# A change to a kernel

A Trainium2 kernel in raw Bass. Each change is traced through the code before it is run; then its result is given, and at the end why.

## The inputs

From the reference program:

~~~python
D_MODEL = 1024
BATCH = 1
SEQ = 1024
DEPTH = 2
CHUNK = 64
N_EVEN = (DEPTH + 1) // 2
N_ODD = DEPTH // 2
RMS_EPS = 1e-6
RWKV_WIDTH = D_MODEL // 2
RWKV_HEAD_DIM = 64
RWKV_HEADS = RWKV_WIDTH // RWKV_HEAD_DIM
RWKV_DECAY_RANK = 64
RWKV_A_RANK = 64
RWKV_GATE_RANK = 128
RWKV_COLS = 3 * RWKV_WIDTH + RWKV_DECAY_RANK + RWKV_A_RANK + RWKV_GATE_RANK
RWKV_GN_EPS = 64e-5
LRU_WIDTH = D_MODEL // 2
LRU_BLOCKS = 8
LRU_BLOCK_DIM = LRU_WIDTH // LRU_BLOCKS
CONV_WIDTH = 4
LRU_C = 8.0
LRU_COLS = 2 * LRU_WIDTH
AB_COLS = RWKV_COLS + LRU_COLS
AB_MIX_WIDTH = RWKV_WIDTH + LRU_WIDTH
HGRN_WIDTH = D_MODEL
HGRN_EXPAND = 128
HGRN_HEADS = HGRN_WIDTH // HGRN_EXPAND
HGRN_COLS = 4 * HGRN_WIDTH
N_GROUPS = 4
EXPERTS_PER_GROUP = 8
N_EXPERTS = N_GROUPS * EXPERTS_PER_GROUP
TOP_K = 2
EXPERT_FF = 512
ROUTE_BLOCK = 128
kernel_name = "hybrid_rwkv7_rglru_hgrn2_hmoe"
~~~

The reference program's inputs, by name, type and shape:

~~~text
x: float32 [1, 1024, 1024]
norm_mix: float32 [2, 1024]
norm_ffn: float32 [2, 1024]
norm_final: float32 [1024]
ab_w_in: float32 [1, 1024, 2816]
rw_mu: float32 [1, 1792]
rw_w0: float32 [1, 512]
rw_w2: float32 [1, 64, 512]
rw_a0: float32 [1, 512]
rw_a2: float32 [1, 64, 512]
rw_g2: float32 [1, 128, 512]
rw_k_k: float32 [1, 512]
rw_k_a: float32 [1, 512]
rw_r_k: float32 [1, 8, 64]
rw_ln_w: float32 [1, 512]
rw_ln_b: float32 [1, 512]
lru_conv_w: float32 [1, 4, 512]
lru_conv_b: float32 [1, 512]
lru_w_a: float32 [1, 8, 64, 64]
lru_b_a: float32 [1, 512]
lru_w_x: float32 [1, 8, 64, 64]
lru_b_x: float32 [1, 512]
lru_lambda: float32 [1, 512]
ab_w_out: float32 [1, 1024, 1024]
c_w_in: float32 [1, 1024, 4096]
c_lower_bound: float32 [2, 1024]
c_norm_w: float32 [1, 1024]
c_w_out: float32 [1, 1024, 1024]
moe_w_group: float32 [2, 1024, 4]
moe_b_group: float32 [2, 4]
moe_w_expert: float32 [2, 1024, 32]
moe_b_expert: float32 [2, 32]
moe_w_gate: float32 [2, 32, 1024, 512]
moe_w_up: float32 [2, 32, 1024, 512]
moe_w_down: float32 [2, 32, 512, 1024]
~~~

## The kernel

This version passes the check below. Parts that the changes do not touch are left out, as marked.

~~~python
from contextlib import ExitStack, contextmanager
import concourse.bass as bass
from concourse import mybir
F32 = mybir.dt.float32
F32R = mybir.dt.float32r
I32 = mybir.dt.int32
U32 = mybir.dt.uint32
ALU = mybir.AluOpType
ACT = mybir.ActivationFunctionType
AX = mybir.AxisListType
P = 128
D = 1024
S = 1024
KT = D // P
TT = S // P
# ... lines 16 to 20 left out
HD = 64
# ... lines 22 to 30 left out
NG, EPG, NE, FF = 4, 8, 32, 512
NOV = 2 * S // P
NBLK = NE + NOV
# ... lines 34 to 45 left out
def phase(nc, c):
    with ExitStack() as ctx:
        held, sems, tag = ExitStack(), [], nc.next_id()
        def sem(name, by_pool_dma=False):
            if by_pool_dma:
                return c.ctx.enter_context(nc.semaphore(f"{name}_{tag}"))
# ... lines 52 to 54 left out
        def sb(name, shape, dt=F32):
            return ctx.enter_context(nc.sbuf_tensor(f"{name}_{tag}", shape, dt))
# ... lines 57 to 62 left out
def bcast(ap, axis, n):
    ap = ap.unsqueeze(axis)
    shape = list(ap.shape)
    shape[axis] = n
    return ap.to_broadcast(shape)
# ... lines 68 to 70 left out
def mix_in(nc, c, a, proj, h_T, h_low, b):
# ... lines 72 to 87 left out
    with phase(nc, c) as (sem, sb):
# ... lines 89 to 127 left out
        with nc.Block() as block:
# ... lines 129 to 161 left out
            def _(pool):
                ch = Chain(pool, made)
                ch(pool.memset(c.ident[:], 1.0))
                ch(pool.affine_select(out=c.ident[:], in_=c.ident[:], pattern=[[-1, P]], compare_op=ALU.is_equal,
                                      fill=0.0, base=0, channel_multiplier=1))
# ... lines 167 to 179 left out
                for p in (0, HD):
                    def keep(view, pattern, base, mult=0):
                        ch(pool.affine_select(out=view, in_=view, pattern=pattern, compare_op=ALU.is_ge, fill=0.0,
                                              base=base, channel_multiplier=mult))
# ... lines 184 to 437 left out
            def _(dve):
# ... lines 439 to 447 left out
                def low(t):
                    dve.wait_ge(h_high_done, t + 1)
                    bk, tok = 4 + 2 * (t % 2), slice(t * P, (t + 1) * P)
                    dve.tensor_tensor(h_low[:, :, tok], ps[:, bk:bk + 2, :].rearrange("p b (k n) -> p (b k) n", k=4),
                                      h_T[:, :, tok].bitcast(F32), ALU.subtract).then_inc(h_low_done, 1)
                def weight_low(i):
                    dve.wait_ge(w_high, i + 1)
                    dve.tensor_tensor(wl[:, i % 2], wt[:], wh[:, i % 2].bitcast(F32), ALU.subtract).then_inc(w_low, 1)
# ... lines 456 to 507 left out
                def decay_sums(js):
# ... lines 509 to 517 left out
                    ch(dve.tensor_tensor(tmp[:, two], end[:, two], mid[:, two], ALU.subtract))
                    dve.tensor_tensor(tmp[:, two, 0:NCH - 1], tmp[:, two, 0:NCH - 1], mid[:, two, 1:NCH], ALU.add).then_inc(step_ready, 1)
                    for j in js:
                        ch(dve.tensor_tensor(chunked(B2[j]), chunked(B2[j]), bcast(mid[:, j, :], 2, HD), ALU.subtract))
                        dve.tensor_tensor(ab[:, j, :], B2[j], ab[:, j, :], ALU.subtract).then_inc(first_ready, 1)
# ... lines 523 to 592 left out
def rwkv_chunks(nc, c, a, proj, b):
# ... lines 594 to 596 left out
    NI = 2 * NPAIR
# ... lines 598 to 600 left out
    with phase(nc, c) as (sem, sb):
# ... lines 602 to 616 left out
        at = 0
        def part(n):
            nonlocal at
            at += n
            return early[:, at - n:at]
        LO = part(NLV * NI * HD).rearrange("p (l i n) -> p l i n", l=NLV, i=NI)
        LT, MT = (part(4 * NI * HD).rearrange("p (f i m n) -> p f i m n", f=2, i=NI, m=2) for _ in range(2))
        X = part(2 * NI * HD).rearrange("p (f i n) -> p f i n", f=2, i=NI)
# ... lines 625 to 650 left out
        with nc.Block() as block:
# ... lines 652 to 662 left out
            def _(pe):
# ... lines 664 to 725 left out
                def t1(f, lv):
# ... lines 727 to 729 left out
                    for g in range(2):
                        if lv:
                            pe.wait_ge(x_next, 2 * (NLV * f + lv) - 1 + g)
                        for j in range(NPAIR):
                            for h, q in halves:
                                n = g * NPAIR + j
                                last = pe.matmul(t1_at(g)[q, js(j)], LO[q, lv, n, :], X[q, f % 2, n, :], start=True, stop=True)
# ... lines 737 to 973 left out
            def _(dve):
                ch = Chain(dve, order)
                ident64 = b.ident64
                up = lambda lv: bcast(c.upper[:, lv, :], 1, NI)
                def x_start(f):
                    dve.wait_ge(low_out, f + 1)
                    ch(dve.tensor_tensor(X[:, f % 2], LW[:], bcast(c.lower_1, 1, NI), ALU.mult))
                    dve.tensor_tensor(X[:, f % 2], X[:, f % 2], bcast(ident64, 1, NI), ALU.add).then_inc(x_first, 1)
                def xt_start(f):
                    dve.wait_ge(lt_out, 2 * f + 2)
                    ch(dve.tensor_tensor(XT[:, f % 3], LT[:, f % 2, :, 0, :], up(0), ALU.mult))
                    dve.tensor_tensor(XT[:, f % 3], XT[:, f % 3], bcast(ident64, 1, NI), ALU.add)
                def level(f, lv):
                    dve.tensor_tensor(LO[:, lv], LT[:, f % 2, :, 0, :], up(lv + 1), ALU.mult).then_inc(lo_done, 1)
                def masks_r(f):
                    dve.tensor_tensor(RB[:, f % 2], LT[:, f % 2, :, 1, :], bcast(c.strict_incl[:, 1, :], 1, NI), ALU.mult).then_inc(masks_done, 1)
                    dve.wait_ge(mt_out, f + 1)
                    for m in range(2):
                        ins = dve.tensor_tensor(MK[:, f % 2, m], MT[:, f % 2, :, m, :], bcast(c.strict_incl[:, m, :], 1, NI), ALU.mult)
                    ins.then_inc(mk_done, 1)
                def x_add(f, lv):
                    for g in range(2):
                        dve.wait_ge(dx_done, 2 * (NLV * f + lv) + g + 1)
                        if lv < NLV - 1:
                            xg = of_group(X[:, f % 2], g)
# ... lines 999 to 1060 left out
                    if nxt:
                        xt_start(f + 1)
                        level(f + 1, 0)
                    else:
                        bonus_rows(6)
                        bonus_rows(7)
                    if seq:
                        state(f - 1, 1)
                state(NTURN - 1, 0)
                for u in range(len(units)):
                    finish(u)
def moe(nc, c, a, layer, y, w_out, next_gain, fetch=None, early=False, split=None, h_high=None, h_low=None, next_w=None, out=None):
    gain = a["norm_ffn"][layer]
    last_norm = h_high is None
    w_gate, w_up, w_down = a["moe_w_gate"][layer], a["moe_w_up"][layer], a["moe_w_down"][layer]
    NL = NG + NE
    GU, DN = FF * KT // D, FF // P
    NPC = 2 * GU + DN
    KP = KT // GU
    FAR = 8192.0
    with phase(nc, c) as (sem, sb):
        x_in, y_in, y_last = (sem(n, True) for n in ("x_in", "y_in", "y_last"))
        gain_in, par_in, made, squared, var_ready, std_ready, hn_ready, turned, copied_a, copied_v = (
            sem(n) for n in ("gain_in", "par_in", "made", "squared", "var_ready", "std_ready", "hn_ready", "turned",
                             "copied_a", "copied_v"))
        rows_in = [sem("rows_in0"), sem("rows_in1")]
        wo_high, wo_low, y_high, y_low, y_used, projected, added = (
            sem(n) for n in ("wo_high", "wo_low", "y_high", "y_low", "y_used", "projected", "added"))
        next_in, combined, next_squared, next_var, next_std, next_ready, next_turned, high_done, low_done, kept = (
            sem(n) for n in ("next_in", "combined", "next_squared", "next_var", "next_std", "next_ready", "next_turned",
                             "high_done", "low_done", "kept"))
        order, summed, group_shift, group_exp, pair_shift, pair_exp, picked, ranked, spread, placed, tables = (
            sem(n) for n in ("order", "summed", "group_shift", "group_exp", "pair_shift", "pair_exp", "picked", "ranked",
                             "spread", "placed", "tables"))
        scales, mixed = sem("scales"), sem("mixed")
        gate_up_dead, first_in, first_high, first_low = (sem(n) for n in ("gate_up_dead", "first_in", "first_high", "first_low"))
        x_ready, x_free, y_ready, y_free, y_all = (sem(n) for n in ("x_ready", "x_free", "y_ready", "y_free", "y_all"))
        raw_in = [sem(f"raw_in{p}") for p in range(NPC)]
        res_in = raw_in[0:TT]
        high_made, low_made, w_ready, w_free = sem("high_made"), sem("low_made"), sem("w_ready"), sem("w_free")
        x_turned, xh_made, xh_ready, xl_ready = sem("x_turned"), sem("xh_made"), sem("xh_ready"), sem("xl_ready")
        g_done, u_done, silu_ready, hid_ready = sem("g_done"), sem("u_done"), sem("silu_ready"), sem("hid_ready")
        hid_turned, hh_made, hh_ready, hl_ready = sem("hid_turned"), sem("hh_made"), sem("hh_ready"), sem("hl_ready")
        d_done, order_a, order_p, used = sem("d_done"), sem("order_a"), sem("order_p"), sem("used")
        ps = c.ps
        def lay(first, *rest):
            for tensors in rest:
                with ExitStack() as under:
                    for name, dt, shape in tensors:
                        at[name] = under.enter_context(nc.sbuf_tensor(f"{name}_moe{layer}", shape, dt))[:]
            for name, dt, shape in first:
                at[name] = sb(name, shape, dt)[:]
        at = {}
        f32 = lambda name, *shape: (name, F32, [P, *shape])
        f32r = lambda name, *shape: (name, F32R, [P, *shape])
        lay([f32r("w_high", NPC, D), f32r("w_low", NPC, D)],
            [f32("y_in_place", KT, S), f32r("wo_high", KT, D), f32r("wo_low", KT, D)],
            [f32("w_high_first", NPC, D), f32("w_low_first", 2 * GU, D),
             f32("prod", TT, EPG, NG), *(f32(n, TT, EPG) for n in ("e_logits", "e_rest", "e_hot1", "e_hot2")),
             f32("sel", 2, NE, TT), f32("rank_sel", 2, NE, TT),
             *(f32(n, NE, TT) for n in ("sel_both", "counts", "rank", "far")), f32("cmp_blocks", NE, EPG),
             *(f32(n, NE) for n in ("n_blocks", "over", "over_end", "jump")), *(f32(n, 2 * TT) for n in ("row_f", "block_f", "pos_f")),
             f32("cmp_over", NOV, NE), f32("over_expert", NOV), f32("turns_cmp", NOV // 2), f32("turns_f", 1),
             *(f32(n, NBLK) for n in ("no_row", "place_f", "second"))],
            [f32("out_rows", TT, D)])
        lay([f32("w_raw", NPC, D)],
            [f32("raw_first", 2 * GU, D), f32("hn", 2, D), f32("h_T", 2, KT, P)])
        lay([f32r("x_high", 2, KT, P), f32r("x_low", 2, KT, P)],
            [f32r("at_pos", 2 * TT, P), f32("reach", 2 * TT, NBLK + 1), f32r("at_block", 2 * TT, NBLK)],
            [f32("next_rows", 2, D), f32("square_out", D), *(f32(n, TT) for n in ("next_sums", "next_var", "next_std", "next_rstd"))])
        lay([f32("hidden", FF), f32r("hidden_high", DN, P), f32r("hidden_low", DN, P)],
            [f32("w_router", KT, NL), f32("b_router", NL), f32("tokens_before", P), f32("iota", P), f32("iota_128", EPG),
             f32("block_bounds", NBLK + 1), f32("expert_rows_at", NE), f32("restart", NE, TT), f32("place", 2, TT),
             *(f32(n, TT) for n in ("square_sums", "var", "std", "rstd")), f32("logits", TT, NL),
             *(f32(n, TT) for n in ("gmax", "gsum", "ggate", "m1", "m2", "rden", "first")),
             *(f32(n, TT, NG) for n in ("g_shift", "g_sel", "g_tmp"))])
        lay([f32("y_rows", D)], [f32("gain_rows", D)], [f32("next_gain", D)])
        lay([f32("x_rows", D)], [f32("row_scale", TT, P)])
        xg, scale_by = at["x_rows"], at["row_scale"]
        gate = sb("gate_of", [P, 2, TT])
        src_tok, dst_row = sb("token_of_row", [P, NBLK], I32), sb("place_of_row", [P, NBLK], I32)
        block_expert, n_turns = sb("block_expert", [P, NBLK], I32), sb("turns", [P, 2], I32)
        idx = sb("row_index", [P, 2], I32)
        raw, wh, wl, xh, xl = (at[n] for n in ("w_raw", "w_high", "w_low", "x_high", "x_low"))
        hid, hh, hl, yb = (at[n] for n in ("hidden", "hidden_high", "hidden_low", "y_rows"))
        wo_h, wo_l, hn, h_T, gb = (at[n] for n in ("wo_high", "wo_low", "hn", "h_T", "gain_rows"))
        w_rows = c.w_out_rows if early else raw
        if split is not None:
            wo_h, wo_l = split
        at_pos, reach, at_blk = at["at_pos"], at["reach"], at["at_block"]
        wr, bias, upper, it = (at[n] for n in ("w_router", "b_router", "tokens_before", "iota"))
        i128, bounds, e_rows, restart, place = (at[n] for n in ("iota_128", "block_bounds", "expert_rows_at", "restart", "place"))
        ss, var, std, rstd, lg = (at[n] for n in ("square_sums", "var", "std", "rstd", "logits"))
        col = {n: at[n] for n in ("gmax", "gsum", "ggate", "m1", "m2", "rden", "first")}
        gsh, gsel, gtmp = (at[n] for n in ("g_shift", "g_sel", "g_tmp"))
        prod, ex, ex2, oh1, oh2 = (at[n] for n in ("prod", "e_logits", "e_rest", "e_hot1", "e_hot2"))
        sel, both, incl, rank, far, rsel = (at[n] for n in ("sel", "sel_both", "counts", "rank", "far", "rank_sel"))
        cmp8, nblk, over, oend, jump = (at[n] for n in ("cmp_blocks", "n_blocks", "over", "over_end", "jump"))
        rowf, blkp1, pos = (at[n] for n in ("row_f", "block_f", "pos_f"))
        cmpo, ovf, tcmp, turnf = (at[n] for n in ("cmp_over", "over_expert", "turns_cmp", "turns_f"))
        none, dstf, second = (at[n] for n in ("no_row", "place_f", "second"))
        hn2, gb2, ss2, var2, std2, rstd2 = (at[n] for n in ("next_rows", "next_gain", "next_sums", "next_var", "next_std", "next_rstd"))
        if last_norm:
            hn2 = at["out_rows"]
        NB = TT if last_norm else 2
        summed_tiles = TT if last_norm else TT // 2
        def sum_bank(t):
            return 2 * (t % 4) if last_norm else 4 + 2 * (t % 2)
        B_P, B_TR, B_L, B_R, B_S, B_T = 0, 5, 4, 5, 6, 7
        B_X, B_G, B_U, B_H, B_Y = 0, 2, 3, 4, 6
        gate_up, down_p = range(2 * GU), range(2 * GU, NPC)
        N_MADE = 10
        def first_row(t):
            return KT - 1 if split is not None and t < 2 else 0
        def turns(eng):
            eng.wait_ge(tables, 1)
            return eng.value_load(n_turns[0:1, 0:1], min_val=NE // 2, max_val=NBLK // 2)
        with nc.Block() as block:
            @block.sync
            def _(sp):
                def expert(b):
                    return sp.value_load(block_expert[0:1, bass.ds(b, 1)], min_val=0, max_val=NE - 1)
                def split_done():
                    take(sp, low_made)
                    sp.sem_inc(w_ready, 1)
                def load(e, pieces, fresh=False):
                    for p in pieces:
                        if not fresh:
                            split_done()
                        w, k0, kn = (w_down, p - 2 * GU, 1) if p >= 2 * GU else ((w_gate, w_up)[p // GU], p % GU * KP, KP)
                        src = w[e if isinstance(e, slice) else bass.ds(e, 1), k0 * P:(k0 + kn) * P].rearrange("e (p k) f -> p (e k) f", k=kn)
                        sp.dma_start(raw[:, p, :].rearrange("p (k f) -> p k f", k=kn), src).then_inc(raw_in[p], 16)
                for k in range(KT):
                    if fetch is not None:
                        sp.dma_start(c.res[:, k, :], fetch[k * P:(k + 1) * P, :]).then_inc(res_in[k], 16)
                    if k == 0:
                        sp.dma_start(gb, gain.partition_broadcast(P)).then_inc(gain_in, 16)
                sp.dma_start(wr[:, :, 0:NG], a["moe_w_group"][layer].rearrange("(k p) g -> p k g", p=P)).then_inc(par_in, 16)
                sp.dma_start(wr[:, :, NG:NL], a["moe_w_expert"][layer].rearrange("(k p) g -> p k g", p=P)).then_inc(par_in, 16)
                sp.dma_start(bias[:, 0:NG], a["moe_b_group"][layer].partition_broadcast(P)).then_inc(par_in, 16)
                sp.dma_start(bias[:, NG:NL], a["moe_b_expert"][layer].partition_broadcast(P)).then_inc(par_in, 16)
                for t in range(TT):
                    sp.wait_ge(hn_ready, t + 1)
                    sp.dma_start(c.rows[t * P:(t + 1) * P, :], hn[:, t % 2, :]).then_inc(rows_in[t % 2], 16)
                    if split is None:
                        sp.wait_ge(wo_low, t + 1)
                    load(slice(0, 1), [t], fresh=True)
                sp.wait_ge(summed, TT)
                for q in range(2):
                    sp.wait_ge(rows_in[q], 16 * TT // 2)
                load(slice(0, 1), down_p, fresh=True)
                load(slice(1, 2), gate_up)
                n = turns(sp)
                with sp.Fori(1, n) as i:
                    e = [expert(2 * i - 1 + d) for d in range(3)]
                    for d in range(2):
                        load(e[d + 1], gate_up)
                        load(e[d], down_p)
                for _p in gate_up:
                    split_done()
                load(expert(2 * n - 1), down_p)
                for _p in down_p:
                    split_done()
                if not last_norm:
                    sp.wait_ge(gate_up_dead, 1)
                    w_t = next_w.rearrange("(k p) m -> p k m", p=P)
                    for m in range(4):
                        sp.dma_start(c.first_raw[:, 1, m], w_t[:, :, HGRN_ORDER[m] * D:HGRN_ORDER[m] * D + P]).then_inc(first_in, 16)
                sp.wait_ge(y_all, 1)
                for i in range(2 * TT):
                    t, k = i // 2, i % 2
                    if i >= NPC:
                        sp.wait_ge(used, i - NPC + 1)
                    sp.dma_start(raw[:, i % NPC, :], c.ys[k * S + t * P:k * S + (t + 1) * P, :]).then_inc(raw_in[i % NPC], 16)
                    if i == 1:
                        sp.dma_start(gb2, next_gain.partition_broadcast(P)).then_inc(next_in, 16)
                for t in range(TT):
                    if last_norm:
                        sp.wait_ge(next_ready, t + 1)
                        sp.dma_start(out[t * P:(t + 1) * P, :], hn2[:, t % NB, :]).then_inc(rows_in[t % 2], 16)
                    else:
                        sp.wait_ge(combined, t + 1)
                        sp.dma_start(c.res_rows[t * P:(t + 1) * P, :], c.res[:, t, :]).then_inc(kept, 16)
                if last_norm:
                    for q in range(2):
                        sp.wait_ge(rows_in[q], 16 * TT)
                else:
                    sp.wait_ge(kept, 16 * TT)
            @block.gpsimd
            def _(pool):
                ch = Chain(pool, made)
                ch(pool.iota(it, [[1, P]], base=0, channel_multiplier=0, allow_small_or_imprecise_dtypes=True))
                ch(pool.iota(i128, [[P, EPG]], base=0, channel_multiplier=0, allow_small_or_imprecise_dtypes=True))
                ch(pool.iota(bounds, [[P, NBLK + 1]], base=0, channel_multiplier=0, allow_small_or_imprecise_dtypes=True))
                ch(pool.iota(e_rows, [[P, NE]], base=0, channel_multiplier=0, allow_small_or_imprecise_dtypes=True))
                ch(pool.iota(place, [[S, 2], [P, TT]], base=1, channel_multiplier=1, allow_small_or_imprecise_dtypes=True))
                ch(pool.memset(upper, 1.0))
                ch(pool.affine_select(out=upper, in_=upper, pattern=[[1, P]], compare_op=ALU.is_gt, fill=0.0,
                                      base=0, channel_multiplier=-1))
                ch(pool.memset(restart, 1.0))
                ch(pool.memset(restart[:, :, 0:1], 0.0))
                ch(pool.memset(xg, 0.0))
                assert ch.n == N_MADE
                clear_used(pool, c)
                pool.wait_ge(rows_in[0], 16 * TT // 2)
                pool.wait_ge(rows_in[1], 16 * TT // 2)
                pool.wait_ge(tables, 1)
                m = pool.value_load(n_turns[0:1, 1:2], min_val=NE // 2 - 2, max_val=NBLK // 2 - 2)
                def gather(b, arrival):
                    take(pool, x_free)
                    pool.tensor_copy(idx[:, 0:1], src_tok[:, b]).then_inc(order_p, 1)
                    take(pool, order_p)
                    pool.indirect_dma_start(xg, None, c.rows, bass.IndirectOffsetOnAxis(ap=idx[:, 0:1], axis=0),
                                            bounds_check=S - 1, oob_is_err=False).then_inc(arrival, 16)
                def gathered(arrival, landed):
                    pool.wait_ge(arrival, landed)
                    pool.sem_inc(x_ready, 1)
                def scatter(b, arrival):
                    take(pool, y_ready)
                    pool.tensor_copy(idx[:, 1:2], dst_row[:, b]).then_inc(order_p, 1)
                    take(pool, order_p)
                    pool.indirect_dma_start(c.ys, bass.IndirectOffsetOnAxis(ap=idx[:, 1:2], axis=0), yb, None,
                                            bounds_check=2 * S - 1, oob_is_err=False).then_inc(arrival, 16)
                def scattered(arrival, landed):
                    pool.wait_ge(arrival, landed)
                    pool.sem_inc(y_free, 1)
                for b in range(4):
                    gather(slice(b, b + 1), x_in)
                    gathered(x_in, 16 * (b + 1))
                scatter(slice(0, 1), y_in)
                with pool.Fori(0, m) as i:
                    for q in range(2):
                        gather(bass.ds(2 * i + 4 + q, 1), x_in)
                        scattered(y_in, 32 * i + 16 * (q + 1))
                        gathered(x_in, 32 * i + 16 * (q + 5))
                        scatter(bass.ds(2 * i + 1 + q, 1), y_in)
                scattered(y_in, 32 * m + 16)
                for d in range(3):
                    scatter(bass.ds(2 * m + 1 + d, 1), y_last)
                    scattered(y_last, 16 * (d + 1))
                pool.sem_inc(y_all, 1)
            @block.scalar
            def _(act):
                def y_part(t):
                    if t >= 2:
                        act.wait_ge(y_used, t - 1)
                    act.copy(xh[:, t % 2, first_row(t):], y[:, first_row(t):, t * P:(t + 1) * P]).then_inc(y_high, 1)
                def square(t):
                    act.wait_ge(added, 2 * t + 2)
                    if t >= 2:
                        act.wait_ge(rows_in[t % 2], 16 * (t // 2))
                        act.wait_ge(turned, 2 * (t - 1))
                    act.activation(hn[:, t % 2, :], c.res[:, t, :], ACT.Square, accum_out=ss[:, t:t + 1]).then_inc(squared, 1)
                def root(t):
                    act.wait_ge(var_ready, t + 1)
                    act.activation(std[:, t:t + 1], var[:, t:t + 1], ACT.Sqrt).then_inc(std_ready, 1)
                def turned_out(t):
                    act.wait_ge(turned, 2 * t + 1)
                    if t >= 2:
                        act.wait_ge(summed, t - 1)
                    act.copy(h_T[:, t % 2, 0:4, :], ps[:, B_TR, :].rearrange("p (k n) -> p k n", k=4)).then_inc(copied_a, 1)
                def high(pieces, fresh=False):
                    for p in pieces:
                        take(act, raw_in[p], 16)
                        if not fresh:
                            take(act, w_free)
                        act.copy(wh[:, p, :], raw[:, p, :]).then_inc(high_made, 1)
# ... lines 1328 to 1362 left out
                def next_square(t):
# ... lines 1364 to 1366 left out
                    act.activation(at["square_out"], c.res[:, t, :], ACT.Square, accum_out=ss2[:, t:t + 1]).then_inc(next_squared, 1)
# ... lines 1368 to 1422 left out
            def _(pe):
# ... lines 1424 to 1542 left out
                pe.wait_ge(made, N_MADE)
                flat = both.rearrange("p e t -> p (e t)")
                pe.matmul(ps[:, B_R, 0:NE * TT], upper, flat, start=True, stop=True)
                pe.matmul(ps[:, B_S, 0:NE * TT], c.ones[:], flat, start=True, stop=True).then_inc(ranked, 1)
                stay_warm(12)
                pe.wait_ge(spread, 1)
                for i in range(2 * TT):
                    last = pe.matmul(ps[:, B_T, 0:NBLK], at_pos[:, i, :], at_blk[:, i, :], start=i == 0, stop=i == 2 * TT - 1)
# ... lines 1551 to 1578 left out
            def _(dve):
# ... lines 1580 to 1583 left out
                def y_rest(t):
# ... lines 1585 to 1588 left out
                    dve.tensor_tensor(xl[:, t % 2, k:], y[:, k:, t * P:(t + 1) * P], xh[:, t % 2, k:].bitcast(F32), ALU.subtract).then_inc(y_low, 1)
# ... lines 1590 to 1605 left out
                def first_hot(hot, src, top, n):
                    ch(dve.tensor_reduce(top, src, AX.X, ALU.max))
                    ch(dve.tensor_tensor(hot, src, bcast(top, 2, n), ALU.is_equal))
                    ch(dve.scalar_tensor_tensor(out=hot, in0=hot, scalar=-64.0, in1=bcast(it[:, 0:n], 1, TT),
                                                op0=ALU.mult, op1=ALU.add))
                    ch(dve.tensor_reduce(col["first"], hot, AX.X, ALU.min))
                    ch(dve.tensor_tensor(hot, hot, bcast(col["first"], 2, n), ALU.is_equal))
                def low(pieces):
                    for p in pieces:
                        take(dve, high_made)
                        dve.tensor_tensor(wl[:, p, :], raw[:, p, :], wh[:, p, :].bitcast(F32), ALU.subtract).then_inc(low_made, 1)
                def x_low(q):
                    take(dve, xh_made)
                    dve.tensor_tensor(xl[:, q], ps[:, B_X:B_X + 2, :].rearrange("p b (k n) -> p (b k) n", k=4),
                                      xh[:, q].bitcast(F32), ALU.subtract).then_inc(xl_ready, 1)
                def hidden():
                    take(dve, silu_ready)
                    take(dve, u_done)
                    dve.tensor_tensor(hid, hid, ps[:, B_U, :], ALU.mult).then_inc(hid_ready, 1)
                def hidden_low():
                    take(dve, hh_made)
                    dve.tensor_tensor(hl.rearrange("p k n -> p (k n)"), ps[:, B_H, :],
                                      hh.rearrange("p k n -> p (k n)").bitcast(F32), ALU.subtract).then_inc(hl_ready, 1)
                def step(q, last=False):
                    if not last:
                        low(range(0, 2))
                        x_low(1 - q)
                        low(range(2, 2 * GU))
                    hidden()
                    low(down_p)
                    hidden_low()
                y_rest(0)
                for k in range(KT if split is None else 0):
                    dve.wait_ge(wo_high, k + 1)
                    dve.tensor_tensor(wo_l[:, k, :], w_rows[:, k, :], wo_h[:, k, :].bitcast(F32), ALU.subtract).then_inc(wo_low, 1)
                y_rest(1)
                dve.wait_ge(gain_in, 16)
                for t in range(TT):
                    if t and t + 1 < TT:
                        y_rest(t + 1)
                    add(t, 0)
                    if t:
                        turned_out(t - 1)
                    add(t, 1)
                    mean_square(t)
                    rows(t)
                turned_out(TT - 1)
                low(gate_up[0:3])
                dve.wait_ge(made, N_MADE)
                dve.wait_ge(summed, TT)
                ch(dve.tensor_tensor(lg, ps[:, B_L, 0:TT * NL].rearrange("p (t n) -> p t n", t=TT), bcast(bias, 1, TT), ALU.add))
                g = lg[:, :, 0:NG]
                first_hot(gsel, g, col["gmax"], NG)
                dve.tensor_tensor(gsh, g, bcast(col["gmax"], 2, NG), ALU.subtract).then_inc(group_shift, 1)
                ch(dve.tensor_tensor(prod, lg[:, :, NG:NL].rearrange("p t (g e) -> p t e g", g=NG),
                                     bcast(gsel, 2, EPG), ALU.mult))
                ch(dve.tensor_reduce(ex, prod, AX.X, ALU.add))
                first_hot(oh1, ex, col["m1"], EPG)
                ch(dve.scalar_tensor_tensor(out=ex2, in0=oh1, scalar=-BIG, in1=ex, op0=ALU.mult, op1=ALU.add))
                first_hot(oh2, ex2, col["m2"], EPG)
                for k, oh in enumerate((oh1, oh2)):
                    ch(dve.tensor_tensor(sel[:, k].rearrange("p (g e) t -> p t g e", g=NG), bcast(gsel, 3, EPG),
                                         bcast(oh, 2, NG), ALU.mult))
                dve.tensor_tensor(both, sel[:, 0], sel[:, 1], ALU.add).then_inc(picked, 1)
                dve.tensor_tensor(col["m2"], col["m2"], col["m1"], ALU.subtract).then_inc(pair_shift, 1)
                dve.wait_ge(group_exp, 1)
                ch(dve.tensor_reduce(col["gsum"], gtmp, AX.X, ALU.add))
                ch(dve.reciprocal(col["ggate"], col["gsum"]))
                dve.wait_ge(ranked, 1)
                within, total = (ps[:, q, 0:NE * TT].rearrange("p (e t) -> p e t", e=NE) for q in (B_R, B_S))
                ch(dve.tensor_tensor_scan(incl.rearrange("p e t -> p (e t)"), restart.rearrange("p e t -> p (e t)"),
                                          ps[:, B_S, 0:NE * TT], 0.0, ALU.mult, ALU.add))
                ch(dve.tensor_tensor(cmp8, incl[:, :, TT - 1:TT].to_broadcast([P, NE, EPG]), bcast(i128, 1, NE), ALU.is_gt))
                ch(dve.tensor_reduce(nblk, cmp8, AX.X, ALU.add))
                ch(dve.tensor_scalar(over, nblk, -1.0, 0.0, ALU.add, ALU.max))
                ch(dve.tensor_tensor_scan(oend, c.ones[:, 0:NE], over, 0.0, ALU.mult, ALU.add))
                ch(dve.tensor_tensor(jump, oend, over, ALU.subtract))
                ch(dve.scalar_tensor_tensor(out=jump, in0=jump, scalar=float(NE - 1), in1=it[:, 0:NE], op0=ALU.add, op1=ALU.subtract))
                ch(dve.tensor_tensor(rank, within, incl, ALU.add))
                ch(dve.tensor_tensor(rank, rank, total, ALU.subtract))
                ch(dve.scalar_tensor_tensor(out=far, in0=rank, scalar=float(P), in1=bcast(jump, 2, TT), op0=ALU.is_ge, op1=ALU.mult))
                ch(dve.scalar_tensor_tensor(out=rank, in0=far, scalar=float(P), in1=rank, op0=ALU.mult, op1=ALU.add))
                ch(dve.tensor_tensor(rank, rank, bcast(e_rows, 2, TT), ALU.add))
                ch(dve.tensor_tensor(rsel, sel, bcast(rank, 1, 2), ALU.mult))
# ... lines 1690 to 1701 stand in the diff
                ch(dve.tensor_reduce(ovf, cmpo, AX.X, ALU.add))
                ch(dve.tensor_scalar(block_expert[:, NE:NBLK], ovf, float(NE - 1), None, ALU.min))
                ch(dve.tensor_scalar(tcmp, it[:, 0:NOV // 2], 2.0, None, ALU.mult))
                ch(dve.tensor_tensor(tcmp, tcmp, oend[:, NE - 1:NE].to_broadcast([P, NOV // 2]), ALU.is_lt))
                ch(dve.tensor_reduce(turnf, tcmp, AX.X, ALU.add))
                ch(dve.tensor_scalar(n_turns[:, 0:1], turnf, float(NE // 2), None, ALU.add))
                ch(dve.tensor_scalar(n_turns[:, 1:2], turnf, float(NE // 2 - 2), None, ALU.add))
                dve.wait_ge(pair_exp, 1)
                ch(dve.tensor_scalar(col["rden"], col["m2"], 1.0, None, ALU.add))
                ch(dve.reciprocal(col["rden"], col["rden"]))
                ch(dve.tensor_tensor(gate[:, 0, :], col["rden"], col["ggate"], ALU.mult))
                ch(dve.tensor_tensor(gate[:, 1, :], gate[:, 0, :], col["m2"], ALU.mult))
                low(gate_up[3:5])
                dve.wait_ge(placed, 1)
                ch(dve.tensor_scalar(none, ps[:, B_T, 0:NBLK], 0.0, FAR, ALU.is_equal, ALU.mult))
                ch(dve.scalar_tensor_tensor(out=dstf, in0=ps[:, B_T, 0:NBLK], scalar=-1.0, in1=none, op0=ALU.add, op1=ALU.add))
                ch(dve.tensor_copy(dst_row[:], dstf))
                ch(dve.tensor_scalar(second, dstf, float(S), -float(S), ALU.is_ge, ALU.mult))
                dve.tensor_tensor(src_tok[:], dstf, second, ALU.add).then_inc(tables, 1)
                dve.wait_ge(tables, 1)
                n = turns(dve)
                low(gate_up[5:])
                x_low(0)
                step(0)
                with dve.Fori(1, n):
                    step(1)
                    step(0)
                step(1, last=True)
                def combine(t):
                    if t < summed_tiles:
                        i, b = 2 * t + 1, sum_bank(t)
                        take(dve, raw_in[i % NPC], 16)
                        dve.wait_ge(mixed, t + 1)
                        dve.scalar_tensor_tensor(out=c.res[:, t, :], in0=raw[:, i % NPC, :], scalar=gate[:, 1, t:t + 1],
                                                 in1=ps[:, b:b + 2, :].rearrange("p b n -> p (b n)"), op0=ALU.mult, op1=ALU.add).then_inc(used, 2)
                        dve.wait_ge(used, 2 * t + 2)
                        dve.sem_inc(combined, 1)
                        return
                    for k in range(2):
                        i = 2 * t + k
                        take(dve, raw_in[i % NPC], 16)
                        if k:
                            dve.wait_ge(used, i)
                        last = dve.scalar_tensor_tensor(out=c.res[:, t, :], in0=raw[:, i % NPC, :], scalar=gate[:, k, t:t + 1],
                                                        in1=c.res[:, t, :], op0=ALU.mult, op1=ALU.add)
                        last.then_inc(used, 1)
                    dve.wait_ge(used, 2 * t + 2)
                    dve.sem_inc(combined, 1)
                dve.tensor_tensor(scale_by, bcast(c.ident[:], 1, TT), bcast(gate[:, 0, :], 2, P), ALU.mult).then_inc(scales, 1)
                def next_mean(t):
                    dve.wait_ge(next_squared, t + 1)
                    dve.tensor_scalar(var2[:, t:t + 1], ss2[:, t:t + 1], 1.0 / D, EPS, ALU.mult, ALU.add).then_inc(next_var, 1)
                def next_rows(t):
                    dve.wait_ge(next_std, t + 1)
                    if t >= 2 and not last_norm:
                        dve.wait_ge(next_turned, t - 1)
                    ch(dve.reciprocal(rstd2[:, t:t + 1], std2[:, t:t + 1]))
                    dve.scalar_tensor_tensor(out=hn2[:, t % NB, :], in0=c.res[:, t, :], scalar=rstd2[:, t:t + 1], in1=gb2,
                                             op0=ALU.mult, op1=ALU.mult).then_inc(next_ready, 1)
                def next_low(t):
                    dve.wait_ge(high_done, t + 1)
                    b, tok = 2 * (t % 2), slice(t * P, (t + 1) * P)
                    dve.tensor_tensor(h_low[:, :, tok], ps[:, b:b + 2, :].rearrange("p b (k n) -> p (b k) n", k=4),
                                      h_high[:, :, tok].bitcast(F32), ALU.subtract).then_inc(low_done, 1)
                for m in range(4 if not last_norm else 0):
                    dve.wait_ge(first_high, m + 1)
                    dve.tensor_tensor(c.first_w[:, 1, m], c.first_raw[:, 1, m], c.first_w[:, 0, m].bitcast(F32),
                                      ALU.subtract).then_inc(first_low, 1)
                combine(0)
                dve.wait_ge(next_in, 16)
# ... lines 1772 to 1790 left out
def hgrn(nc, c, w, lower_bound, norm_w, h_T, h_low, y_T, w_out):
    w_t = w.rearrange("(k p) m -> p k m", p=P)
    NL = len(HLEVELS)
    with phase(nc, c) as (sem, sb):
# ... lines 1795 to 1804 left out
        with nc.sbuf_tensor("w_out_ring", [P, RING, D], F32) as ring:
# ... lines 1806 to 1826 left out
        def make_masks(pool):
            ch = Chain(pool, s["masks_made"])
            ch(pool.memset(mask[:], 1.0))
            for i, hw in enumerate(HLEVELS):
                up = mask[:, i, :].rearrange("p (n h q) -> p n h q", h=2, q=hw)
                for pat, base, mult in (([[-2 * hw, P // (2 * hw)], [1000, 2], [0, hw]], -1000, 1),
                                        ([[2 * hw, P // (2 * hw)], [0, 2], [0, hw]], hw - 1, -1)):
                    ch(pool.affine_select(out=up, in_=up, pattern=pat, compare_op=ALU.is_ge, fill=0.0, base=base,
                                          channel_multiplier=mult))
# ... lines 1836 to 1844 left out
        with nc.Block() as block:
# ... lines 1846 to 1874 left out
            def _(pe):
# ... lines 1876 to 1895 left out
                def level_gram(lv):
# ... lines 1897 to 1901 left out
                    for n in range(TT):
                        if hw >= 32:
                            for i in range(m):
                                at = n * P + 2 * hw * i
                                last = pe.matmul(ps[2 * hw * i:2 * hw * i + hw, 4 + b, n * HD + hw * i:n * HD + hw * (i + 1)],
                                                 e[:, at:at + hw], e[:, at + hw:at + 2 * hw], start=True, stop=True)
                        else:
                            for i in range(4):
                                at, m4 = n * P + 32 * i, m // 4
                                last = pe.matmul(ps[32 * i:32 * i + 32, 4 + b, n * HD + 16 * i:n * HD + 16 * (i + 1)],
                                                 e[:, at:at + 32], later[:, n * m + i * m4:n * m + (i + 1) * m4, :], start=True, stop=True)
# ... lines 1913 to 2130 left out
            def _(dve):
# ... lines 2132 to 2134 left out
                def low(m):
                    take(dve, high_made)
                    dve.tensor_tensor(wl[:, m % 2], wt[:], wh[:, m % 2].bitcast(F32), ALU.subtract).then_inc(low_made, 1)
# ... lines 2138 to 2140 left out
                dve.tensor_tensor(l0[:], l0[:], lm[:], ALU.subtract)
                ch(dve.tensor_tensor(l1[:], l1[:], lm[:], ALU.subtract))
# ... lines 2143 to 2152 left out
                def pick_diagonal():
                    for b in range(2):
                        take(dve, gram_done[b])
                        link(dve.copy_predicated(SC[:, 4 * b:4 * b + 4, :], bcast(c.ident[:].bitcast(U32), 1, 4),
                                                 ps[:, 4 + b, :].rearrange("p (n t) -> p n t", n=4)))
                        dve.sem_inc(gram_free[b], 1)
                def pick(lv):
# ... lines 2160 to 2165 left out
                    dve.copy_predicated(into, bcast(which, 1, TT), ps[:, 4 + b, :].rearrange("p (n m q) -> p n m q", n=TT, m=m)).then_inc(s["order"], 1)
# ... lines 2167 to 2169 left out
                def diff(lv):
                    v, hw = level_view(BC[:], lv), HLEVELS[lv]
                    ref = v[:, :, hw - 1:hw].to_broadcast([P, S // (2 * hw), 2 * hw])
                    dve.tensor_tensor(level_view(E[:, lv % 4, :], lv), v, ref, ALU.subtract).then_inc(s["diff_ready"], 1)
# ... lines 2174 to 2194 left out
                def row_low(*ks):
                    for k in ks:
                        dve.wait_ge(out_high, k + 1)
                        dve.tensor_tensor(h_low[:, k, :], ring[:, k % RING, :], h_T[:, k, :].bitcast(F32), ALU.subtract).then_inc(out_low, 1)
                def step(h, par, more, ahead=True):
# ... lines 2200 to 2202 left out
                    for lv in range(2, NL):
                        pick(lv - 2)
                        scale(lv, par, behind=lv - 2)
                        if not more and lv in (4, 5):
# ... lines 2207 to 2209 left out
                            dve.tensor_tensor(c.x_ahead[:, 2 + t, 0, 0:7 * P].rearrange("p (k n) -> p k n", k=7),
                                              y_T[:, 0:7, t * P:(t + 1) * P], high.bitcast(F32), ALU.subtract).then_inc(x_low, 1)
# ... lines 2212 to 2215 left out
                        if lv + 2 == NL:
                            bc = BC[:].rearrange("p (n q) -> p n q", q=P)
                            dve.tensor_tensor(KD[:].rearrange("p (n q) -> p n q", q=P), bc[:, :, P - 1:P].to_broadcast([P, TT, P]), bc,
                                              ALU.subtract).then_inc(s["diff_ready"], 1)
# ... lines 2220 to 2270 left out
def trunk(nc, a, out):
    c = Chip()
    with ExitStack() as ctx:
        def sb(name, shape, dt=F32):
            return ctx.enter_context(nc.sbuf_tensor(name, shape, dt))
# ... lines 2276 to 2279 left out
        with nc.sbuf_tensor("x_ahead", [P, 4, 2, S], F32R) as c.x_ahead:
# ... lines 2281 to 2287 left out
        c.ys = nc.dram_tensor("expert_rows", [2 * S, D], F32).ap()
        c.first_done = ctx.enter_context(nc.semaphore("first_done"))
        c.w_out_in = [ctx.enter_context(nc.semaphore(f"w_out_in{k}")) for k in range(KT)]
        with nc.sbuf_tensor("below_w_out", [P, 3 * KT, D], F32), nc.sbuf_tensor("w_out_rows", [P, KT, D], F32) as c.w_out_rows:
            pass
        with nc.sbuf_tensor("proj", [P, AB_TILES, S], F32) as proj, nc.sbuf_tensor("head_ones", [P, P], F32) as c.head_ones, ExitStack() as mix:
            def mb(name, shape):
                return mix.enter_context(nc.sbuf_tensor(name, shape, F32))
# ... lines 2296 to 2303 left out
            with nc.sbuf_tensor("h_high", [P, KT, S], F32R) as h_T, nc.sbuf_tensor("h_low", [P, KT, S], F32R) as h_low:
                mix_in(nc, c, a, proj, h_T, h_low, b)
            rwkv_chunks(nc, c, a, proj, b)
        with ExitStack() as later:
            with nc.sbuf_tensor("first_w", [P, 2, 4, KT, P], F32R) as c.first_w:
                pass
            with nc.sbuf_tensor("first_raw", [P, 2, 4, KT, P], F32) as c.first_raw:
# ... lines 2311 to 2314 left out
        with nc.sbuf_tensor("hgrn_y_h", [P, 3 * KT, S], F32):
# ... lines 2316 to 2343 left out
~~~

## The check

Each version is built for the chip and then run in the instruction-level simulator with its race detector on. The run must end, and the outputs must be finite and agree with the reference within bounds. A version can fail by a data race, a semaphore race, a deadlock, NaN or inf, wrong values, a read of memory that it has not written, or a refusal by the build. The simulator fills memory that was never written with NaN and refuses most reads of bytes that still belong to an earlier tile. The race detector takes semaphore waits and drains, with what follows from them, as order. Queue order serves between TensorE's matmuls and transposes, except in the row-tile case below; on another engine it does not order a compute instruction's write after an earlier compute instruction's read, whatever the distance. It also counts as data races, when nothing orders them, two engines on one PSUM bank and 32-partition quadrant, reads included; two matmuls from different row tiles of one tiling mode into one bank and quadrant; and two Pool instructions in which different Q7 cores both read or both write the same 16 partitions, the cores being counted from each operand's start partition. A wait on an engine's compute instruction covers its earlier compute instructions. Most reads of SBUF or PSUM bytes last written under another tensor's name are refused, padding included.

## Change 1, to the kernel above

~~~diff
--- before.py
+++ after.py
@@ -1690,12 +1690,12 @@
                 ch(dve.tensor_reduce(rowf.rearrange("p (k t) -> p k t", k=2), rsel.rearrange("p k e t -> p k t e"), AX.X, ALU.add))
                 for q in range(2):
                     dve.wait_ge(rows_in[q], 16 * TT // 2)
-                ch(dve.tensor_tensor(reach, bcast(rowf, 2, NBLK + 1), bcast(bounds, 1, 2 * TT), ALU.is_ge))
-                ch(dve.tensor_reduce(blkp1, reach, AX.X, ALU.add))
-                ch(dve.tensor_scalar(blkp1, blkp1, -float(P), float(P), ALU.mult, ALU.add))
-                ch(dve.tensor_tensor(pos, rowf, blkp1, ALU.add))
+                ch(dve.tensor_scalar(blkp1, rowf, 1.0 / P, 0.5 / P - 0.5, ALU.mult, ALU.add))
+                ch(dve.tensor_scalar(blkp1, blkp1, 8388608.0, None, ALU.add))
+                ch(dve.tensor_scalar(blkp1, blkp1, -8388608.0, None, ALU.add))
+                ch(dve.scalar_tensor_tensor(out=pos, in0=blkp1, scalar=-float(P), in1=rowf, op0=ALU.mult, op1=ALU.add))
                 ch(dve.tensor_tensor(at_pos, bcast(pos, 2, P), bcast(it, 1, 2 * TT), ALU.is_equal))
-                ch(dve.tensor_tensor(reach[:, :, 0:NBLK], reach[:, :, 0:NBLK], reach[:, :, 1:NBLK + 1], ALU.subtract))
+                ch(dve.tensor_tensor(reach[:, :, 0:NBLK], bcast(blkp1, 2, NBLK), bcast(it[:, 0:NBLK], 1, 2 * TT), ALU.is_equal))
                 dve.tensor_tensor(at_blk, reach[:, :, 0:NBLK], bcast(place.rearrange("p k t -> p (k t)"), 2, NBLK), ALU.mult).then_inc(spread, 1)
                 ch(dve.tensor_copy(block_expert[:, 0:NE], it[:, 0:NE]))
                 ch(dve.tensor_tensor(cmpo, bcast(oend, 1, NOV), bcast(it[:, 0:NOV], 2, NE), ALU.is_le))
~~~

### Trace

1. The diff, hunk by hunk. There is one hunk, in `moe`'s vector program.
   - The `reach` compare, its reduction, the scaling and the `pos` add are removed.
   - Three `tensor_scalar` on `blkp1` replace them: times 1/128 with an offset, plus 2^23, minus 2^23.
   - `pos` becomes `blkp1*-128 + rowf`.
   - `reach[:, :, 0:NBLK]` becomes an equality of `blkp1` with `it[:, 0:48]`.
   - The buffers are `rowf`, `blkp1`, `pos` [P,16], `reach` [P,16,49] and `it`. No PSUM bank, allocation or semaphore changes.

2. Waits and operands. Each new instruction is wrapped in `ch(...)` as the removed ones were, and both `rows_in` waits stay above. `it` is written by Pool under `made`, covered by `dve.wait_ge(made, N_MADE)`. `reach` is written in columns 0..47 and then read only in 0..47, so the unwritten column 48 is never read. `bounds` loses its reader, which leaves no dangling wait. All operands are in SBUF with shape [128,16] or [128,16,48], fp32 except `reach`, which is `f32r`, and both immediates are legal. Ordering closes on `ch` and these waits.

3. What `rowf` holds. `rank` is the strict count of earlier pairs for the expert, because `upper` uses `is_gt`; then `e_rows` (128e) is added, and far rows move to overflow blocks. So a row is 128b + r with b in 0..47 and r in 0..127. The old code gave `pos` = r and a one-hot on b.

4. First new line: x = row/128 + (1/256 − 1/2) = b + (2r − 127)/256. Rows are below 6144, so this is exact in fp32. x runs from b − 0.496 to b + 0.496, with no ties.

5. Does adding 2^23 round x to b for a middle block? For b = 5, r = 0: x = 4.504, and the sum lies above 2^23, where fp32 spacing is 1. It rounds to 2^23 + 5, and the subtraction gives 5. For r = 127: x = 5.496 also gives 5. For b = 47, r = 127: 47.496 gives 47. Blocks 1 and up are right, since x is at least 0.504.

6. Block 0 has negative x. For r = 0: x = −0.49609, and 8388608 − 0.49609 = 8388607.50391. This is below 2^23, where fp32 spacing is 0.5. The nearest values are 8388607.5 (0.0039 away) and 8388608 (0.496 away), so 8388607.5 is stored. `blkp1` is an F32 tensor and each step is its own instruction, so that stored value is what the next one reads: −0.5.

7. Extent. The result is −0.5 while x < −0.25, that is 2r − 127 < −64, so r = 0..31. For r = 32, x = −63/256 = −0.246, which rounds to 8388608 and gives 0. From r = 64 on x is positive and gives 0. So the first 32 rows of expert 0 are mishandled.

8. Consequence for those rows. `pos` = 0.5·128 + r = 64 + r, and `reach` compares −0.5 with 0..47, all unequal, so `at_blk` is all zero. The matmul into `B_T` adds nothing for these pairs. Table entries (r, block 0) for r = 0..31 stay 0, so `none` = 8192 and `dstf` = 8191. `dst_row` = 8191 exceeds `bounds_check=2 * S - 1`, and `src_tok` = 7167 exceeds `S - 1`. With `oob_is_err=False` both DMAs skip the row. `xg` was memset to 0, so the gather leaves finite data.

9. Does anything else write those pairs' places in `c.ys`? The printed writer is `scatter`, one place per table entry, and these places are named by no entry. `c.ys` is a fresh `dram_tensor`; no printed line zeroes it. Any pair sent to expert 0 has rank from 0, so r = 0 exists as soon as expert 0 gets one pair; 2048 pairs over 32 experts average 64.

10. The reader: `sp.dma_start(raw[:, i % NPC, :], c.ys[k * S + t * P:...])` copies every place, including the unwritten ones, which hold NaN in the simulator. `combine` multiplies `raw` by `gate` and adds into `c.res`, so NaN enters the residual. In the first such layer nothing earlier has filled `c.ys`.

11. Deadlock: loop counts come from `oend` and `turnf`, both unchanged, so the semaphore counts balance and the run reaches its end.

12. Weighing: synchronisation and legality hold. The magic-number rounding fails for negative x in block 0, dropping up to 32 rows of expert 0 and leaving their result rows unwritten. With NaN fill, the forecast is NaN in the residual and outputs; on stale finite DRAM it would be wrong values instead, and a refusal of the unwritten read is the less likely form.

Verdict before the run: it produces NaN or inf (chance of passing: 4 in 100).

### Result

The version produced NaN or inf.

~~~text
NonfiniteError: expert_rows has 3072 nan elements, 2.34375%
~~~

## Trying a fix

Steps 6 to 10 found this fault. The message's 3072 elements are three rows of D = 1024 in `expert_rows`, `c.ys`; 2.34375% makes the base one 128-row read. Rounding must keep unit spacing below the added constant too: 12582912.0, 1.5 times 2^23, supplies that.

~~~diff
--- before.py
+++ after.py
@@ -1692,6 +1692,6 @@
                     dve.wait_ge(rows_in[q], 16 * TT // 2)
                 ch(dve.tensor_scalar(blkp1, rowf, 1.0 / P, 0.5 / P - 0.5, ALU.mult, ALU.add))
-                ch(dve.tensor_scalar(blkp1, blkp1, 8388608.0, None, ALU.add))
-                ch(dve.tensor_scalar(blkp1, blkp1, -8388608.0, None, ALU.add))
+                ch(dve.tensor_scalar(blkp1, blkp1, 12582912.0, None, ALU.add))
+                ch(dve.tensor_scalar(blkp1, blkp1, -12582912.0, None, ALU.add))
                 ch(dve.scalar_tensor_tensor(out=pos, in0=blkp1, scalar=-float(P), in1=rowf, op0=ALU.mult, op1=ALU.add))
                 ch(dve.tensor_tensor(at_pos, bcast(pos, 2, P), bcast(it, 1, 2 * TT), ALU.is_equal))
~~~

For x from -0.496 to 47.496 every sum lies between 2^23 and 2^24, where fp32 spacing is 1, and no x is a tie. Block 0 becomes 0, so `pos` is r and the one-hot is right for all rows. Both constants are exact in fp32; shapes, waits and the `ch` count stay as they were. What remains is a fault in the rest of the change that the NaN hid, which the recount does not show. Chance of passing: 95 in 100.

The patched version passed the check.

The run confirms that the patch cures the fault: with two constants altered the version passes, so no second fault hid behind the NaN; it was not run on a chip. The patch adds no wait and gives up nothing of the change, which keeps its arithmetic in place of the `reach` compare and reduction.

## Why change 1 failed

The deciding rule is fp32 arithmetic: the spacing is 0.5 just below 2^23 and 1 from 2^23 up to 2^24, so a constant of 2^23 is sure to round to whole numbers only when the input is not negative. The removed lines never rounded: they counted the `bounds` that a row had reached, exact in every block. The Trainium skill's VectorE page gives FP32 internal compute, so a chip that rounds to nearest would drop the same rows and combine whatever that DRAM held (not run).

The trace in hindsight. The forecast was right. Steps 6 to 8 decided it, and recounted they hold. Step 12's "NaN in the residual and outputs", like step 10's "NaN enters the residual", is false as the first report: the message names `expert_rows`, the source of the load, before `combine` adds it into `c.res`. Step 11's "the run reaches its end" did not come about either, since the error ended the run at that read; its point, that the change makes no deadlock, stands. Step 9 rested partly on left-out lines, where something could have filled `c.ys`; the NaN in `expert_rows` settles that the rows were unwritten. The three rows reported fit three places of one 128-row tile, out of at most 32 dropped pairs. The patched version changes the two constants alone, and its pass agrees with steps 3 to 5 on the layout of the rows.

To carry over. When a comparison is replaced by rounding through an added fp32 constant, check with the smallest and the largest input that every sum stays between 2^23 and 2^24: just under 2^23 the spacing is 0.5, so a negative input can come out as a half. A constant such as 1.5 × 2^23 leaves room on both sides.
